# A change to a kernel

A Trainium2 kernel in raw Bass for eight cores. Each change is traced through the code before it is run; then its result is given, and at the end why.

## The inputs

From the reference program:

~~~python
D_MODEL = 4096
BATCH = 4
SEQ = 4096
DEPTH = 1
MIX_WIDTH = D_MODEL
HEAD_DIM = 128
A_WIDTH = MIX_WIDTH // 2
A_HEADS = A_WIDTH // HEAD_DIM
A_KEY_DIM = 128
A_KEY_WIDTH = A_HEADS * A_KEY_DIM
B_WIDTH = MIX_WIDTH - A_WIDTH
B_GROUP_DIM = 128
B_GROUPS = B_WIDTH // B_GROUP_DIM
GMLP_CHUNK = 128
GLA_CHUNK = 64
IN_COLS = 2 * A_KEY_WIDTH + 2 * A_WIDTH + 2 * B_WIDTH
D_FF = ((8 * D_MODEL + 3 * 256 - 1) // (3 * 256)) * 256
PLE_DIM = 256
EPS = 1e-6
kernel_name = "hymba_hgrn2_gmlp_hybrid"
def setup_inputs(seed: int = 0) -> dict:
    key = jax.random.key(seed)
    ks = jax.random.split(key, 20)
    nrm = jax.random.normal
    f32 = jnp.float32
    def gain(k, shape):
        return 1.0 + 0.01 * nrm(k, shape, f32)
    return {
        "x": nrm(ks[0], (BATCH, SEQ, D_MODEL), f32),
        "p": nrm(ks[1], (DEPTH, BATCH, SEQ, PLE_DIM), f32),
        "pre_mix_w": gain(ks[2], (DEPTH, D_MODEL)),
        "w_in": nrm(ks[3], (DEPTH, D_MODEL, IN_COLS), f32) * D_MODEL ** -0.5,
        "lb_param": nrm(ks[4], (DEPTH + 1, A_KEY_WIDTH), f32) * 0.5,
        "a_norm_w": gain(ks[5], (DEPTH, A_WIDTH)),
        "gmlp_ln_w": gain(ks[6], (DEPTH, B_WIDTH)),
        "gmlp_ln_b": 0.01 * nrm(ks[7], (DEPTH, B_WIDTH), f32),
        "w_spatial": nrm(ks[8], (DEPTH, B_GROUPS, GMLP_CHUNK, GMLP_CHUNK), f32) * GMLP_CHUNK ** -0.5,
        "b_spatial": gain(ks[9], (DEPTH, B_GROUPS, GMLP_CHUNK)),
        "w_out": nrm(ks[10], (DEPTH, MIX_WIDTH, D_MODEL), f32) * MIX_WIDTH ** -0.5,
        "post_mix_w": gain(ks[11], (DEPTH, D_MODEL)),
        "pre_ffn_w": gain(ks[12], (DEPTH, D_MODEL)),
        "w_gate": nrm(ks[13], (DEPTH, D_MODEL, D_FF), f32) * D_MODEL ** -0.5,
        "w_up": nrm(ks[14], (DEPTH, D_MODEL, D_FF), f32) * D_MODEL ** -0.5,
        "w_down": nrm(ks[15], (DEPTH, D_FF, D_MODEL), f32) * D_FF ** -0.5,
        "post_ffn_w": gain(ks[16], (DEPTH, D_MODEL)),
        "w_ple": nrm(ks[17], (DEPTH, PLE_DIM, D_MODEL), f32) * PLE_DIM ** -0.5,
        "w_ple_gate": nrm(ks[18], (DEPTH, D_MODEL, D_MODEL), f32) * D_MODEL ** -0.5,
        "post_ple_w": gain(ks[19], (DEPTH, D_MODEL)),
    }
~~~

## The kernel

This version passes the check below. Parts that the changes do not touch are left out, as marked.

~~~python
import numpy as np
import concourse.bass as bass
import concourse.mybir as mybir
from contextlib import ExitStack
from concourse.bass_utils import run_bass_kernel_spmd
F32, BF16 = mybir.dt.float32, mybir.dt.bfloat16
AF = mybir.ActivationFunctionType
ALU = mybir.AluOpType
AX = mybir.AxisListType
D = 4096
KC = 32
T = 1024
# ... lines 13 to 15 left out
NP = NJ // 2
NG = 2 * (NP - 2)
ND = KC // 2
NT = NG + 2 * ND
# ... lines 20 to 23 left out
SIGNALS = {
    "pe": {"setup": "cols resones wt rst bias", "rstd": "hones mones xones fones tones", "proj": "proj", "front": "vT kT",
           "score": "score", "update": "us", "out_a": "o oones", "value": "v", "gmlp": "u z", "mix_out": "out",
           "ramp": "ramp pramp", "mixer": "ga up", "product": "P", "down": "dn", "gate": "pg pl"},
# ... lines 28 to 37 left out
class Count:
    def __init__(self, nc, es, engine):
        self.of, self.n, self.at, self.dry = {}, {}, {}, True
        for name, things in SIGNALS[engine].items():
            sem = es.enter_context(nc.semaphore(f"{engine}_{name}"))
# ... lines 43 to 47 left out
    def inc(self, thing, *key):
        name, sem = self.of[thing]
        self.n[name] = self.n.get(name, 0) + 1
        self.at[(thing,) + key] = self.n[name]
        return sem, 1
    def when(self, thing, *key):
        return self.sem(thing), 0 if self.dry else self.at[(thing,) + key]
class Landings:
    def __init__(self, nc, es, name, n):
        self.sems = [es.enter_context(nc.semaphore(f"{name}_landed{i}")) for i in range(n)]
        self.i, self.at, self.dry = 0, {}, True
    def restart(self):
        self.i, self.dry = 0, False
    def inc(self, *key):
        n = len(self.sems)
        self.at[key] = (self.sems[self.i % n], 16 * (self.i // n + 1))
        self.i += 1
        return self.at[key][0], 16
    def when(self, *key):
        return (self.sems[0], 0) if self.dry else self.at[key]
class Dry:
    def then_inc(self, sem, n):
        return self
# ... lines 71 to 78 left out
    def wait_ge(self, sem, value):
        if self.seen.get(sem.name, 0) < value:
            self.e.wait_ge(sem, value)
            self.seen[sem.name] = value
class Ticks:
# ... lines 84 to 87 left out
    def tick(self, n=1):
        while n and self.todo:
            flow, i = self.todo[0]
            if i == flow.steps:
                self.todo.pop(0)
                continue
# ... lines 94 to 99 left out
def build(NB=2, NPB=2, chunks=CHUNKS):
# ... lines 101 to 108 left out
    w_out = din("w_out", [KC, 128, 4096])
    w_gate = din("w_gate", [NJ, 128, 4096])
    w_up = din("w_up", [NJ, 128, 4096])
    w_down = din("w_down", [KC, 128, NJ * 128])
    w_pg = din("w_pg", [KC, 128, 34 * 128])
    vecs_a = din("vecs_a", [112, 128])
    vecs_b = din("vecs_b", [128, 128])
    lnb_row = din("lnb_row", [1, 2048])
    b_sp = din("b_spatial", [1, 2048])
    w_sp = din("w_spatial", [16, 128, 128])
    y = nc.dram_tensor("y", [NB, 2, KC, 128, 512], F32, kind="ExternalOutput").ap()
    def scratch(name, shape, dt=F32):
        return nc.dram_tensor(name, shape, dt).ap()
    mixd = scratch("mixd", [2, KC, 128, 512])
    x1d = scratch("x1d", [2, KC, 128, 512])
    actd = scratch("actd", [NP, 128, 2048], BF16)
    accd = scratch("accd", [2, KC, 128, 512])
    ffd = scratch("ffd", [2, KC, 128, 512])
    td = scratch("td", [2, KC, 128, 512])
    x2d = scratch("x2d", [2, KC, 128, 512])
    rsd = scratch("rsd", [1, 2048])
    wmtd = scratch("wmtd", [128, 2048], BF16)
    biasd = scratch("biasd", [128, 2048])
    sd = scratch("sd", [128, 2048])
    with ExitStack() as es:
        def sb(name, shape, dt):
            return es.enter_context(nc.sbuf_tensor(name, shape, dt))
        ra_sb = sb("ra", [128, 64 * 512], BF16)
        rb_sb = sb("rb", [128, 64 * 512], BF16)
        wk_sb = sb("wk", [128, 77 * 512], BF16)
        cols = sb("cols", [128, 240], F32)
        lbc = sb("lbc", [128, 16], F32)
        oml = sb("oml", [128, 16], F32)
        ident = sb("ident", [128, 128], BF16)
        onesf = sb("onesf", [128, 128], F32)
        mask64 = sb("mask64", [64, 64], F32)
# ... lines 145 to 151 stand in the diff
            big, o = (ra_sb, 0) if u < 64 else (rb_sb, 64) if u < W0 else (wk_sb, W0)
            ap = big[:, (u - o) * 512:(u - o + n) * 512]
            return ap.bitcast(F32) if dt is F32 else ap
        def W(i):
            return W0 + i
        def R(i):
            return 64 * i
        def F(u):
            return uv(u, 2, F32)
        def slab(r, kc, half):
            return uv(R(r) + kc * 2 + half, 1)
        def pbf(i):
            return psum[i][:].bitcast(BF16)
        Sv = uv(W(69), 8, F32).rearrange("p (h v) -> p h v", v=128)
        identf = uv(W(62), 1, F32)[:, 0:128]
        MA, MB, XA, XB = (F(W(u)) for u in (61, 63, 65, 67))
        MACC, XACC = (MA, MB), (XA, XB)
        AC = [F(W(u)) for u in (44, 46, 73, 75)]
        EV = [F(W(u)) for u in (48, 50, 52, 54, 56, 58, 69, 71, 73, 75)]
        EP = [F(W(u)) for u in (45, 47, 49, 51, 53, 55, 57, 59, 73, 75)]
        anw = cols[:, 96:112]
        def wmix(k):
            return cols[:, k:k + 1]
        def wffn(k):
            return cols[:, 32 + k:33 + k]
        def wpmix(k):
            return cols[:, 112 + k:113 + k]
        def wpffn(k):
            return cols[:, 144 + k:145 + k]
        def wpple(k):
            return cols[:, 176 + k:177 + k]
        def stage(g):
            return 0 if g < NG else 1 + (g - NG) // ND
        def pair(g):
            return (g - NG) % ND
        def plain(g):
            return g >= NG and pair(g) == 0
# ... lines 189 to 191 left out
        def plan(stage, key, ap, u0, nu, nk, ncols):
            wat[stage + key] = len(wseq)
# ... lines 194 to 204 left out
        for bk in range(NB):
# ... lines 206 to 230 left out
            for g in range(NG):
# ... lines 232 to 234 left out
            for g in range(NG, NT):
                j0, nj = chunks[stage(g) - 1]
# ... lines 237 to 253 left out
        def operands(s, bk):
            rh, rc = (NPB + bk) % 2, 1 - (NPB + bk) % 2
            if s == 0:
                return quarters(rc), [sixteen(rh, i) for i in (1, 2, 3, 0)]
            if s == 1:
                return ([sixteen(*a) for a in ((rh, 3), (rh, 1), (rh, 2), (rc, 2))],
                        [sixteen(*a) for a in ((rc, 3), (rc, 0), (rh, 0), (rc, 1))])
            return ([sixteen(*a) for a in ((rh, 1), (rc, 0), (rh, 0), (rh, 2))],
                    [sixteen(*a) for a in ((rc, 3), (rc, 2), (rh, 3), (rc, 1))])
        def weight_sums(g, bk):
            if (g if stage(g) == 0 else g + 1) % 2 == 0:
                return [uv(W(16 + 4 * i), 4).rearrange("p (a n) -> p a n", n=512) for i in range(3)]
            return [operands(stage(g), bk)[0][1][:, 4 * i:4 * i + 4, :] for i in range(3)]
# ... lines 267 to 272 left out
        def wview(i):
            _, u0, nu, nk, ncols = wseq[i]
# ... lines 275 to 312 left out
        for bk in range(NB):
# ... lines 314 to 316 left out
        class Norm1:
# ... lines 318 to 325 left out
            def load(self, q, i):
                half, ps, kc = self.seq[i]
                j = i - len(self.bufs)
                if j >= 0:
                    _, pj, kj = self.seq[j]
                    if pj:
                        q.wait_ge(*dve.when("h", self.s, j))
                    elif kj:
# ... lines 334 to 337 left out
            def sync(self, q, i):
                nb = len(self.bufs)
                if i == 0:
                    self.gates[0](q)
                    for j in range(nb - 1):
                        self.load(q, j)
                i = self.at[i][0]
                if i is not None and i + nb - 1 < len(self.seq):
                    self.load(q, i + nb - 1)
            def scalar(self, q, i):
# ... lines 348 to 359 left out
                elif kc == 0:
# ... lines 361 to 375 left out
            def vector(self, q, i):
# ... lines 377 to 386 left out
                elif ps:
# ... lines 388 to 393 left out
        class Setup:
# ... lines 395 to 399 left out
            def sync(self, q, i):
# ... lines 401 to 406 left out
                elif i == 6:
# ... lines 408 to 414 left out
                elif i == 11:
# ... lines 416 to 424 left out
            def tensor(self, q, i):
# ... lines 426 to 433 left out
                elif i == 5:
# ... lines 435 to 437 left out
                elif 7 <= i <= 10:
# ... lines 439 to 447 left out
            def vector(self, q, i):
# ... lines 449 to 452 left out
                elif 1 <= i <= 4:
                    q.wait_ge(*pe.when("wt", i - 1))
                    q.e.tensor_copy(self.wmt[:, (i - 1) * 512:i * 512], psum[4][:]).then_inc(*dve.inc("wmt", i - 1))
                elif i == 5:
                    q.wait_ge(*pe.when("rst"))
                    q.e.tensor_copy(self.rsc[0:16, 128:256], psum[4][0:16, 0:128]).then_inc(*dve.inc("rsr"))
                elif 7 <= i <= 10:
# ... lines 460 to 462 left out
        class Last:
# ... lines 464 to 467 left out
            def load(self, q, k):
# ... lines 469 to 479 left out
            def sync(self, q, i):
                k = i // 2
                if i == 0:
                    self.sync_gate(q)
                    for j in range(len(self.sets)):
                        self.load(q, j)
                if i % 2:
# ... lines 487 to 489 left out
                    if k + len(self.sets) < KC:
                        self.load(q, k + len(self.sets))
# ... lines 492 to 510 left out
        class Sum1:
# ... lines 512 to 515 left out
            def load(self, q, i):
# ... lines 517 to 522 left out
            def sync(self, q, i):
# ... lines 524 to 529 left out
                if i < len(HALVES):
                    self.load(q, i)
# ... lines 532 to 542 left out
        class Sum2:
# ... lines 544 to 549 left out
            def load(self, q, i):
# ... lines 551 to 560 left out
            def sync(self, q, i):
                n = (i - 1) // 2
                if i == 0:
# ... lines 564 to 568 left out
                    self.load(q, 0)
                    self.load(q, 1)
                elif i % 2:
# ... lines 572 to 575 left out
                elif n + 2 < len(HALVES):
                    self.load(q, n + 2)
# ... lines 578 to 591 left out
        class FinA:
# ... lines 593 to 595 left out
            def load(self, q, k):
# ... lines 597 to 600 left out
            def sync(self, q, i):
                if i == 0:
# ... lines 603 to 609 left out
                    for k in range(5):
                        self.load(q, k)
                else:
# ... lines 613 to 615 left out
                    if k + 5 < KC:
                        self.load(q, k + 5)
# ... lines 618 to 722 left out
        for bk in range(NB - 1):
# ... lines 724 to 730 left out
        def tensor_program(e):
            q = Waits(e)
            bg = Ticks(lambda f, i: f.tensor(q, i))
            def use(*key):
                i = wat[key]
                q.wait_ge(*wl.when(i))
# ... lines 737 to 828 left out
            for bk in range(NB):
# ... lines 830 to 981 left out
                for half in range(2):
                    rb = [take() for _ in first]
# ... lines 984 to 993 left out
                for _, i in first:
# ... lines 995 to 1008 left out
                def product(g, i):
# ... lines 1010 to 1012 left out
                    (b11, b12, b21, b22), (t1, t2, t3, t4) = operands(stage(g), bk)
                    X, Q, Y = psum[g % 2][:], psum[2 + g % 2][:], psum[4 + g % 2][:]
                    if i == 1:
                        if g > 1:
                            q.wait_ge(*dve.when("c", bk, g - 2, 12))
                        out, tok, new = X, b11, True
                    elif i == 7:
# ... lines 1020 to 1022 left out
                        q.wait_ge(*dve.when("T3", bk, stage(g)))
                        out, tok, new = Q, t3, True
                    elif i == 6:
                        q.wait_ge(*act.when("r", bk, g, 1))
                        q.wait_ge(*dve.when("S2", bk, g))
                        q.wait_ge(*dve.when("T2", bk, stage(g)))
                        out, tok, new = X, t2, False
                    elif i == 2:
                        if g > 1:
                            q.wait_ge(*dve.when("c", bk, g - 2, 11))
                        out, tok, new = Y, b21, True
                    elif i == 5:
                        q.wait_ge(*act.when("r", bk, g, 2))
                        q.wait_ge(*dve.when("T1", bk, stage(g)))
                        out, tok, new = X, t1, False
                    elif i == 3:
                        q.wait_ge(*act.when("r", bk, g, 3))
                        q.wait_ge(*dve.when("S4", bk, g))
                        out, tok, new = X, b22, False
                    else:
                        q.wait_ge(*dve.when("c", bk, g, 22))
                        q.wait_ge(*dve.when("T4", bk, stage(g)))
                        out, tok, new = Q, t4, False
                    for k in range(16):
                        if i in (1, 2):
                            w = raw0[:, k + (16 if i == 2 else 0), :]
                        elif i in (7, 4):
                            w = raw1[:, k + (16 if i == 4 else 0), :]
                        else:
                            w = chunk_of({6: s2, 5: s1, 3: s4}[i], k)
                        ins = e.matmul(out, w, tok[:, k, :], start=(new and k == 0), stop=(k == 15), skip_group_check=True)
                    ins.then_inc(*pe.inc("P", bk, g, i))
                    done_with(i0, "P", bk, g, 2)
                    done_with(i1, "P", bk, g, 4)
                def eight(g):
                    raws = [use("mm", bk, "raw", g, v) for v in range(2)]
                    b11, b12, b21, b22 = operands(stage(g), bk)[0]
                    for c, b, lo, hi, seen in ((11, 4 + g % 2, b11, b21, 11), (21, 2 + g % 2, b11, b21, 21),
                                               (12, g % 2, b12, b22, 12), (22, 6, b12, b22, 22)):
                        view, i = raws[c // 10 - 1]
                        if c < 22:
# ... lines 1064 to 1070 stand in the diff
                        done_with(i, "P", bk, g, c)
                product(0, 1)
                for g in range(NT):
                    if plain(g):
                        eight(g)
                        product(g + 1, 1)
                        continue
                    for i in ORDER:
                        if i > 1:
                            product(g, i)
                        elif g + 1 < NT and not plain(g + 1):
                            product(g + 1, 1)
                banks = [6, 7, 4, 5, 0, 1, 2, 3]
                freed[6] = [(dve, "c", bk, NG + ND, 22)]
                for g in (NT - 2, NT - 1):
                    freed[g % 2] = [(dve, "c", bk, g, 12)]
                    freed[2 + g % 2] = [(dve, "c", bk, g, 21)]
                    freed[4 + g % 2] = [(dve, "c", bk, g, 11)]
                j0, nj = chunks[2]
                for d in range(KC):
                    view, i = use("mm", bk, "dn", d)
                    for half in range(2):
                        b = take()
                        bank_of["dn", bk, 2, d, half] = b
                        for k in range(nj):
                            if half and d == KC - 1 and k == nj // 2:
                                stat(MA, "f", 0, (dve, "fsum", bk, 0, KC - 1))
                            if d == 0 and half == 0 and k % 2 == 0:
                                q.wait_ge(*ld.when("act", bk, 3, k // 2))
                            ins = e.matmul(psum[b][:], view[:, k, :], uv(act_unit(bk, k // 2) + 2 * half + k % 2, 1),
                                           start=(k == 0), stop=(k == nj - 1))
                        ins.then_inc(*pe.inc("dn", bk, 2, d, half))
                        give(b, dve, "dn", bk, 2, d, half)
                    done_with(i, "dn", bk, 2, d, 1)
                pT = uv(W(69), 4).rearrange("p (k t) -> p k t", t=1024)
                first = [use("pg", bk, "pg", d) for d in range(RG)]
                def per_layer(view, d, half):
                    b = take()
                    bank_of["pl", bk, d, half] = b
                    q.wait_ge(*wl.when("p", bk))
# ... lines 1111 to 1115 left out
                for half in range(2):
                    rb = [take() for _ in first]
# ... lines 1118 to 1162 left out
        def scalar_program(e):
# ... lines 1164 to 1169 left out
            for half in range(2):
                for k in range(KC):
# ... lines 1172 to 1176 left out
                    else:
                        if k > 3:
                            q.wait_ge(*dve.when("ressum", half, k - 3))
                        elif half:
# ... lines 1181 to 1242 left out
            for bk in range(NB):
# ... lines 1244 to 1274 left out
                for g in range(16):
                    for half in range(2):
# ... lines 1277 to 1279 left out
                        elif bk == 0:
# ... lines 1281 to 1294 left out
                def state(H, c):
# ... lines 1296 to 1300 left out
                    elif H.half:
                        q.wait_ge(*dve.when("S", bk, H.u - 1, 7))
                    elif bk == 0:
# ... lines 1304 to 1357 left out
                        q.wait_ge(*pe.when("out", bk, KC - 1, half))
                    e.activation(slab(rc, k, half), xb, AF.Copy, scale=wffn(k)).then_inc(*act.inc("h2", bk, half, k))
                    e.activation(XACC[half] if k == 0 else mb, xb, AF.Square).then_inc(*act.inc("xsq", bk, half, k))
                for k in range(KC):
                    norm2(0, k)
                    if k == 4:
                        rstd(MB, "m", 1)
                rstd(XA, "x", 0)
                norm2(1, 0)
                norm2(1, 1)
                def first_silu(half):
                    for j in range(RJ):
                        q.wait_ge(*dve.when("rampr", bk, half, 2 * j))
                        e.activation(EV[2 * j], EV[2 * j], AF.Silu).then_inc(*act.inc("rsilu", bk, half, j))
                first_silu(0)
                for k in range(2, KC):
                    norm2(1, k)
                rstd(XB, "x", 1)
                first_silu(1)
                for half in range(2):
                    q.wait_ge(*dve.when("ga", bk, RJ, half))
                    e.activation(EV[2 * half], EV[2 * half], AF.Silu).then_inc(*act.inc("silu", bk, "one", half))
                def partial(g, n, i):
                    q.wait_ge(*pe.when("P", bk, g, i))
                    if g > NG + 1:
                        q.wait_ge(*sto.when("acc", bk, stage(g - 2), *tile_of(g - 2, {1: 11, 2: 21, 3: 22}[n])))
                    elif g > 1:
                        q.wait_ge(*dve.when("a", bk, g // 2 + 1, {1: 11, 2: 21, 3: 22}[n]))
                    else:
                        q.wait_ge(*dve.when("a", bk, "one", 1))
                    if g == 1 and n == 3:
                        q.wait_ge(*sto.when("act", bk, 1))
                    e.activation(EV[4 * (g % 2) + n - 1], psum[g % 2][:], AF.Copy).then_inc(*act.inc("r", bk, g, n))
                def silu(g, quarter, n):
                    if g % 2 == 0 and g < NG:
                        t = EV[n]
# ... lines 1394 to 1404 stand in the diff
                        partial(g + 1, 1, 1)
                    silu(g, 22, 2)
                    silu(g, 12, 3)
                    silu(g, 21, 1)
                for c in (22, 12):
                    q.wait_ge(*sto.when("acc", bk, 2, *tile_of(NT - 1, c)))
                q.wait_ge(*dve.when("cs", bk, NT - 1, 21))
                for i in range(2 * KC):
                    d, half = i // 2, i % 2
                    if i == 2 * KC - 1:
                        rstd(MA, "f", 0)
                    o = F(R(rc) + 2 * d) if half == 0 else EV[i % 6]
                    q.wait_ge(*dve.when("dn", bk, 2, d, half))
                    if i > 5:
                        q.wait_ge(*dve.when("fsum", bk, i % 2, (i - 4) // 2))
                    if d == 0:
                        q.wait_ge(*dve.when("x1", bk, 2 * KC - 1))
                    e.activation(MACC[half] if d == 0 else EV[6 + i % 4], o, AF.Square).then_inc(
                        *act.inc("fsq", bk, half, d))
                rstd(MB, "f", 1)
                n = 0
                def summed(d, half):
                    return dve.when("gsum", bk, d, half) if d else act.when("tsq", bk, half, 0)
                def sigmoid(d, half, pool_):
                    nonlocal n
                    e1, e2 = pool_[n % len(pool_)], pool_[(n + 1) % len(pool_)]
                    n += 2
                    q.wait_ge(*pe.when("pg" if d >= RG else "pramp", *((bk, d, half) if d >= RG else (bk, half))))
                    if (bk, d, half) in reuse:
                        pd, ph = reuse[bk, d, half]
                        q.wait_ge(*sto.when("t", bk, ph, pd))
                        q.wait_ge(*summed(pd, ph))
                    e.activation(e1, psum[bank_of["pg", bk, d, half]][:], AF.Sigmoid).then_inc(*act.inc("sig", bk, d, half))
                    return e1, e2
                def squares_of(d, half, e1, e2):
                    q.wait_ge(*dve.when("gate", bk, d, half))
# ... lines 1441 to 1488 left out
        def vector_program(e):
# ... lines 1490 to 1592 left out
            for bk in range(NB):
# ... lines 1594 to 1653 left out
                    e.tensor_tensor(H.rs, psum[4][:], H.rs, ALU.mult).then_inc(*dve.inc("on", *key))
# ... lines 1655 to 1683 left out
                for j in range(KC):
                    for half in range(2):
# ... lines 1686 to 1695 left out
                        elif half and j == 0:
# ... lines 1697 to 1738 left out
                def weight_sum(g):
# ... lines 1740 to 1745 left out
                    elif g == 1:
                        q.wait_ge(*pe.when("up", bk, RJ, 1))
                    else:
                        q.wait_ge(*pe.when("P", bk, g - 2, 22 if plain(g - 2) else 4))
                    q.wait_ge(*wl.when(i1))
                    e.tensor_tensor(s1, a21, a22, ALU.add).then_inc(*dve.inc("S1", bk, g))
                    q.wait_ge(*wl.when(i0))
# ... lines 1753 to 1757 left out
                (b11, b12, b21, b22), (t1, t2, t3, t4) = operands(0, bk)
                q.wait_ge(*act.when("h2", bk, 1, KC - 1))
                q.wait_ge(*act.when("h2", bk, 0, KC - 1))
                e.tensor_tensor(t1, b12, b11, ALU.subtract).then_inc(*dve.inc("T1", bk, 0))
                q.wait_ge(*pool.when("xsum", bk, 1, KC - 1))
                e.tensor_tensor(t3, b22, b12, ALU.subtract).then_inc(*dve.inc("T3", bk, 0))
                q.wait_ge(*dve.when("T1", bk, 0))
                e.tensor_tensor(t2, b22, t1, ALU.subtract).then_inc(*dve.inc("T2", bk, 0))
# ... lines 1766 to 1784 left out
                e.tensor_tensor(t4, b21, t2, ALU.subtract).then_inc(*dve.inc("T4", bk, 0))
                bg.add(sum1[bk])
                def quarter(g, c, tile, acc, half):
# ... lines 1788 to 1797 left out
                    else:
                        q.wait_ge(*act.when("r", bk, g, tile + 1))
                        e.tensor_tensor(t, ps, t, ALU.add).then_inc(*dve.inc("c", *key))
                        q.wait_ge(*dve.when("c", *key))
                        e.tensor_tensor(t, t, XACC[half], ALU.mult).then_inc(*dve.inc("cs", *key))
                    if g % 2:
                        p = g // 2 + 2
                        if c == 11:
                            q.wait_ge(*sto.when("act", bk, p - 1))
                            if p == 2:
                                q.wait_ge(*sto.when("act", bk, 0))
                        q.wait_ge(*act.when("silu", bk, g - 1, c))
                        q.wait_ge(*dve.when("c" if c == 12 else "cs", *key))
                        e.tensor_tensor(staged(p, c // 10 - 1, half), EV[tile], t, ALU.mult).then_inc(*dve.inc("a", bk, p, c))
                def down_quarter(g, c, tile, acc):
                    key, t, ps = (bk, g, c), EV[4 * (g % 2) + tile], psum[acc][:]
                    if c == 12 or plain(g):
                        if g > NG + 1:
                            q.wait_ge(*sto.when("acc", bk, stage(g - 2), *tile_of(g - 2, c)))
                        else:
                            q.wait_ge(*dve.when("a", bk, NP - 1, c))
                        if stage(g) == 1:
                            e.tensor_copy(t, ps).then_inc(*dve.inc("c", *key))
                        else:
                            q.wait_ge(*ld.when("acc", bk, g, c))
                            e.tensor_tensor(t, ps, AC[tile], ALU.add).then_inc(*dve.inc("c", *key))
                    else:
                        q.wait_ge(*act.when("r", bk, g, tile + 1))
                        e.tensor_tensor(t, ps, t, ALU.add).then_inc(*dve.inc("c", *key))
                        if stage(g) == 2:
                            q.wait_ge(*ld.when("acc", bk, g, c))
                            q.wait_ge(*dve.when("c", *key))
                            e.tensor_tensor(t, t, AC[tile], ALU.add).then_inc(*dve.inc("cs", *key))
                for g in range(NT):
                    if plain(g):
                        weight_sum(g + 1)
                        (b11, b12, b21, b22), (t1, t2, t3, t4) = operands(stage(g), bk)
# ... lines 1835 to 1841 stand in the diff
                        e.tensor_tensor(t2, b22, t1, ALU.subtract).then_inc(*dve.inc("T2", bk, stage(g)))
                        q.wait_ge(*dve.when("T2", bk, stage(g)))
                        e.tensor_tensor(t4, b21, t2, ALU.subtract).then_inc(*dve.inc("T4", bk, stage(g)))
                        for c, tile, b in ((11, 0, 4 + g % 2), (21, 1, 2 + g % 2), (12, 3, g % 2), (22, 2, 6)):
                            q.wait_ge(*pe.when("P", bk, g, c))
                            down_quarter(g, c, tile, b)
                        continue
                    for c, i, tile, b in ((11, 2, 0, 4 + g % 2), (22, 5, 2, 2 + g % 2), (12, 3, 3, g % 2), (21, 4, 1, 2 + g % 2)):
                        q.wait_ge(*pe.when("P", bk, g, i))
                        if stage(g):
                            down_quarter(g, c, tile, b)
                        else:
                            quarter(g, c, tile, b, c % 10 - 1)
                        if c == 22:
                            if g + 1 < NT and not plain(g + 1):
                                weight_sum(g + 1)
                            bg.tick(1)
                    if g == NG - 1:
                        bg.all()
                for c in (11, 22, 12, 21):
                    q.wait_ge(*sto.when("acc", bk, 2, *tile_of(NT - 1, c)))
                stg = EV[0:6]
                for i in range(2 * KC):
                    d, half = i // 2, i % 2
                    t = stg[i % 6]
                    if i == 2 * KC - 1:
                        add_up(0)
                    q.wait_ge(*pe.when("dn", bk, 2, d, half))
                    q.wait_ge(*ld.when("accf", bk, i))
                    o = F(R(rc) + 2 * d) if half == 0 else t
                    e.tensor_tensor(o, psum[bank_of["dn", bk, 2, d, half]][:], t, ALU.add).then_inc(
                        *dve.inc("dn", bk, 2, d, half))
                    if d:
                        todo.append((MACC[half], EV[6 + i % 4], "fsum", "fsq", (bk, half, d - 1) if d > 1 else None,
                                     (bk, half, d)))
                    add_up(2)
                add_up(0)
# ... lines 1879 to 1946 left out
        def pool_program(e):
# ... lines 1948 to 1961 left out
            def load(i):
# ... lines 1963 to 1965 left out
                e.dma_start(out=uv(u0, nu)[:, 0:nk * ncols], in_=ap).then_inc(*wl.inc(i))
            q.wait_ge(*dve.when("ressum", 0, KC - 1))
            for s in range(NPB):
                for n, i in enumerate(stage_w["pre", s]):
                    load(i)
                    if s == 0 and n == 3:
                        setup.gpsimd(q, 0)
            for bk in range(NB):
                rh = (NPB + bk) % 2
                rc = 1 - rh
                for n, i in enumerate(stage_w["vu", bk]):
                    if n == 4 and bk == 0:
                        q.wait_ge(*dve.when("S", "p", NPB * 32 - 1, 3))
                    load(i)
                for i in stage_w["hd", bk]:
                    load(i)
                ring = stage_w["mm", bk]
                raw0 = KC + 2 * RJ + 2
                for n, i in enumerate(ring):
                    if raw0 + 4 <= n < raw0 + 2 * NT and not plain((n - raw0) // 2 - 2):
# ... lines 1986 to 1988 left out
                    elif n == raw0 + 2 * NT:
                        q.wait_ge(*dve.when("S4", bk, NT - 2))
                    elif n == raw0 + 2 * NT + 1:
                        q.wait_ge(*pe.when("P", bk, NT - 1, 4))
                        q.wait_ge(*dve.when("S4", bk, NT - 1))
                    elif n == raw0 + 2 * NT + 3:
                        q.wait_ge(*dve.when("cs", bk, NT - 1, 21))
                    load(i)
# ... lines 1997 to 2005 left out
                for n, i in enumerate(ring[:RG]):
                    if n == RG - 1:
                        q.wait_ge(*pe.when("dn", bk, len(chunks) - 1, KC - 1, 1))
                    load(i)
# ... lines 2010 to 2012 left out
                e.dma_start(out=uv(W(69), 4), in_=pin[bk]).then_inc(*wl.inc("p", bk))
# ... lines 2014 to 2020 left out
                for i in ring[RG:]:
                    load(i)
        def sync_program(e):
# ... lines 2024 to 2039 left out
            for bk in range(NB):
# ... lines 2041 to 2080 left out
                        q.wait_ge(*dve.when("out", bk, j, half))
                        e.dma_start(out=mixd[half, j], in_=o).then_inc(*sto.inc("mix", bk, half, j))
                def x_load(half, k):
                    xb, mb = (EV[k % 8], None) if half == 0 else (
                        F(R(rh) + 32 + 4 * (k % 8)), F(R(rh) + 34 + 4 * (k % 8)))
                    if half == 0:
                        if k > 7:
                            q.wait_ge(*act.when("xsq", bk, 0, k - 8))
                            q.wait_ge(*act.when("h2", bk, 0, k - 8))
                        elif k == 0:
                            q.wait_ge(*dve.when("msum", bk, 0, KC - 1))
                            q.wait_ge(*dve.when("msum", bk, 1, KC - 1))
                            for j in range(KC - 5, KC):
                                q.wait_ge(*sto.when("mix", bk, 1, j))
                    else:
                        if k > 7:
                            q.wait_ge(*act.when("xsq", bk, 1, k - 8))
                            if k > 8:
                                q.wait_ge(*pool.when("xsum", bk, 1, k - 8))
                        else:
                            q.wait_ge(*pool.when("xsum", bk, 0, 17 + 2 * k))
                    e.dma_start(out=xb, in_=x[bk, half, k]).then_inc(*ld.inc("nx", bk, half, k))
                    if half:
                        q.wait_ge(*sto.when("mix", bk, 1, k))
                        e.dma_start(out=mb, in_=mixd[1, k]).then_inc(*ld.inc("nm", bk, k))
                for half in range(2):
                    for k in range(7):
                        x_load(half, k)
                    for k in range(7, KC):
                        x_load(half, k)
                bg.add(sum1[bk])
                def act_store(p):
                    if p < 2:
                        q.wait_ge(*dve.when("ramp", bk, 1, 1))
                    if p:
                        for c in (11, 12, 21, 22) if p > 1 else ():
                            q.wait_ge(*dve.when("a", bk, p, c))
# ... lines 2118 to 2130 stand in the diff
                def acc_load(g, c, tile):
                    d, half = tile_of(g, c)
                    if g == NG + ND:
                        q.wait_ge(*sto.when("x1", bk, 1, KC - 1))
                        q.wait_ge(*sto.when("act", bk, NP - 1))
                    q.wait_ge(*sto.when("acc", bk, 1, d, half))
                    e.dma_start(out=AC[tile], in_=accd[half, d]).then_inc(*ld.inc("acc", bk, g, c))
                def acc_store(g, c, tile):
                    d, half = tile_of(g, c)
                    q.wait_ge(*dve.when("cs" if stage(g) == 2 and c != 12 and not plain(g) else "c", bk, g, c))
                    e.dma_start(out=accd[half, d], in_=EV[4 * (g % 2) + tile]).then_inc(*sto.inc("acc", bk, stage(g), d, half))
                act_store(0)
                act_store(1)
                for g in range(NT):
# ... lines 2145 to 2160 stand in the diff
                            last_act_load(p)
                    if g < NG:
                        if g % 2:
                            act_store(g // 2 + 2)
                        continue
                    tiles = ((11, 0), (21, 1), (12, 3), (22, 2)) if plain(g) else ((11, 0), (22, 2), (12, 3), (21, 1))
                    if g == NG + ND:
                        for c, tile in tiles:
                            acc_load(g, c, tile)
                    for c, tile in tiles:
                        acc_store(g, c, tile)
                        if stage(g) == 2 and g + 1 < NT:
                            acc_load(g + 1, c, tile)
                stg = EV[0:6]
                def last_acc_load(i):
                    d, half = i // 2, i % 2
                    if i == 0:
                        for c in (11, 22, 12, 21):
                            q.wait_ge(*sto.when("acc", bk, 2, *tile_of(NT - 2, c)))
                    elif i in (4, 5):
                        q.wait_ge(*sto.when("acc", bk, 2, *tile_of(NT - 1, 11 if i == 4 else 21)))
                    elif i > 5:
                        dp, hp = (i - 6) // 2, i % 2
                        if hp:
                            q.wait_ge(*sto.when("ff", bk, 1, dp))
                            q.wait_ge(*act.when("fsq", bk, 1, dp))
                        else:
                            q.wait_ge(*dve.when("dn", bk, 2, dp, 0))
                    q.wait_ge(*sto.when("acc", bk, 2, d, half))
                    e.dma_start(out=stg[i % 6], in_=accd[half, d]).then_inc(*ld.inc("accf", bk, i))
                for i in range(4):
                    last_acc_load(i)
                for i in range(2 * KC):
                    d, half = i // 2, i % 2
                    q.wait_ge(*dve.when("dn", bk, 2, d, half))
                    e.dma_start(out=ffd[half, d], in_=F(R(rc) + 2 * d) if half == 0 else stg[i % 6]).then_inc(
# ... lines 2197 to 2199 left out
                def q_load(half, k):
# ... lines 2201 to 2212 left out
                    elif half and k > 7:
                        q.wait_ge(*pool.when("qh", bk, 1, k - 8))
                    elif half:
# ... lines 2216 to 2245 left out
                n = 0
                for d in range(RG, nd):
                    for half in range(2):
                        t_store(d, half, pool_)
                        bg.tick(3 if last else 5)
                bg.all()
                if last:
                    pool_ = EP[6:10]
                    n = 0
                    for half in range(2):
                        for d in range(nd, KC):
                            t_store(d, half, pool_)
                            if half:
                                bg.tick(8)
                        if half == 0:
                            bg.add(fin_a)
                    bg.all()
                    def y_load(k):
                        x2, t = F(R(rh) + 4 * (k % 16)), F(R(rh) + 4 * (k % 16) + 2)
                        if k == 0:
                            q.wait_ge(*pe.when("pg", bk, KC - 1, 1))
                        if k > 15:
                            q.wait_ge(*sto.when("y", bk, 1, k - 16))
                        q.wait_ge(*sto.when("x2", bk, k))
                        e.dma_start(out=x2, in_=x2d[1, k]).then_inc(*ld.inc("fx", bk, k))
                        q.wait_ge(*sto.when("t", bk, 1, k))
                        e.dma_start(out=t, in_=td[1, k]).then_inc(*ld.inc("ft", bk, k))
                    for k in range(16):
                        y_load(k)
                    for k in range(KC):
                        q.wait_ge(*dve.when("fa", bk, 1, k))
                        e.dma_start(out=y[bk, 1, k], in_=F(R(rh) + 4 * (k % 16))).then_inc(*sto.inc("y", bk, 1, k))
                        if k + 16 < KC:
                            y_load(k + 16)
            for b in range(NB):
                for half in range(2):
                    for k in range(KC):
                        q.wait_ge(*sto.when("y", b, half, k))
        programs = (tensor_program, vector_program, scalar_program, pool_program, sync_program)
        counts = (pe, dve, act, pool, wl, ld, sto)
        for program in programs:
            program(Dry())
        for count in counts:
            count.restart()
        @block.tensor
        def _(e):
            tensor_program(e)
        @block.vector
        def _(e):
            vector_program(e)
        @block.scalar
        def _(e):
            scalar_program(e)
        @block.gpsimd
        def _(e):
            pool_program(e)
        @block.sync
        def _(e):
            sync_program(e)
    return nc
def blocks_t(a):
    n = a.shape[0] // T
    return np.ascontiguousarray(a.reshape(n, 2, 512, KC, 128).transpose(0, 1, 3, 4, 2))
def col_blocks(w):
    k, n = w.shape
    return np.ascontiguousarray(w.reshape(k // 128, 128, n // 128, 128).transpose(2, 1, 0, 3)).reshape(n // 128, 128, k)
def make_in_maps(inputs, NB, NPB, ncores, seq):
    g = lambda k: np.ascontiguousarray(np.asarray(inputs[k], dtype=np.float32))
    x = g("x")
    p = g("p")[0]
    w_in = g("w_in")[0]
    vecs_a = np.concatenate([g("pre_mix_w")[0].reshape(32, 128), g("pre_ffn_w")[0].reshape(32, 128),
                             g("lb_param").reshape(32, 128), g("a_norm_w")[0].reshape(16, 128)], 0)
    vecs_b = np.concatenate([g("post_mix_w")[0].reshape(32, 128), g("post_ffn_w")[0].reshape(32, 128),
                             g("post_ple_w")[0].reshape(32, 128), g("gmlp_ln_w")[0].reshape(16, 128),
                             g("gmlp_ln_b")[0].reshape(16, 128)], 0)
    w_v = w_in[:, 10240:].reshape(4, 8, 128, 4, 512).transpose(3, 0, 2, 1, 4)
    shared = {
        "w_in": col_blocks(w_in[:, :10240]), "w_v": np.ascontiguousarray(w_v).reshape(16, 128, 4096),
# ... lines 2325 to 2331 left out
    NT = NB * T
    nhalf = seq // NT
    for c in range(ncores):
        b, hf = divmod(c, nhalf)
        m = dict(shared)
        m["x"] = blocks_t(x[b, hf * NT:(hf + 1) * NT])
        m["p"] = np.ascontiguousarray(p[b, hf * NT:(hf + 1) * NT].reshape(NB, T, 2, 128).transpose(0, 3, 2, 1)
# ... lines 2339 to 2341 left out
        else:
            m["xp"] = blocks_t(x[b, hf * NT - NPB * T:hf * NT])
        maps.append(m)
    return maps
def kernel(**inputs):
    NB, NPB = 2, 2
# ... lines 2348 to 2356 left out
~~~

## The check

Each version is built for the chip and then run in the instruction-level simulator with its race detector on. The run must end, and the outputs must be finite and agree with the reference within bounds. A version can fail by a data race, a semaphore race, a deadlock, NaN or inf, wrong values, a read of memory that it has not written, or a refusal by the build. The simulator fills memory that was never written with NaN and refuses most reads of bytes that still belong to an earlier tile.

## Change 1, to the kernel above

~~~diff
--- before.py
+++ after.py
@@ -145,7 +145,7 @@
         st = sb("st", [128, 112], F32)
         psum = [es.enter_context(nc.psum_tensor(f"ps{i}", [128, 512], F32)) for i in range(8)]
         pe, dve, act, pool = (Count(nc, es, n) for n in ("pe", "dve", "act", "pool"))
-        wl, ld, sto = (Landings(nc, es, n, k) for n, k in (("w", 8), ("load", 40), ("store", 40)))
+        wl, ld, sto, qua = (Landings(nc, es, n, k) for n, k in (("w", 8), ("load", 36), ("store", 40), ("quarter", 4)))
         block = es.enter_context(nc.Block())
         W0 = 128
         def uv(u, n, dt=BF16):
@@ -1064,7 +1064,7 @@
                             q.wait_ge(*dve.when("c", bk, g - 2, seen))
                         for k in range(KC):
                             if k % 16 == 0:
-                                q.wait_ge(*ld.when("act", bk, stage(g), k // 16, c % 10 - 1))
+                                q.wait_ge(*qua.when(bk, stage(g), k // 16, c % 10 - 1))
                             ins = e.matmul(psum[b][:], view[:, k, :], (lo if k < 16 else hi)[:, k % 16, :], start=(k == 0),
                                            stop=(k == KC - 1))
                         ins.then_inc(*pe.inc("P", bk, g, c))
@@ -1394,11 +1394,34 @@
                         q.wait_ge(*dve.when("c" if quarter == 12 else "cs", bk, g, quarter))
                         e.activation(t, t, AF.Silu).then_inc(*act.inc("silu", bk, g, quarter))
                 partial(0, 1, 1)
+                def act_load(s, kh, half, b):
+                    p0 = 16 * (s - 1) + 8 * kh
+                    for p in range(p0, p0 + 8):
+                        q.wait_ge(*sto.when("act", bk, p))
+                    e.dma_start(out=b.rearrange("p (k v) n -> p k (v n)", v=2),
+                                in_=actd[p0:p0 + 8, :, half * 1024:(half + 1) * 1024].rearrange("k p n -> p k n")).then_inc(
+                        *qua.inc(bk, s, kh, half))
                 for g in range(NT):
                     if plain(g):
                         partial(g + 1, 1, 1)
                         continue
                     partial(g, 2, 6)
+                    if g + 1 < NT and plain(g + 1):
+                        n11, n12, n21, n22 = operands(stage(g + 1), bk)[0]
+                        if g == NG - 1:
+                            act_load(1, 0, 0, n11)
+                            act_load(1, 1, 0, n21)
+                            partial(g, 3, 5)
+                            act_load(1, 0, 1, n12)
+                            q.wait_ge(*pe.when("P", bk, g, 3))
+                            act_load(1, 1, 1, n22)
+                        else:
+                            act_load(2, 0, 0, n11)
+                            act_load(2, 1, 0, n21)
+                            act_load(2, 0, 1, n12)
+                            partial(g, 3, 5)
+                            act_load(2, 1, 1, n22)
+                        continue
                     silu(g, 11, 0)
                     partial(g, 3, 5)
                     if g + 1 < NT and not plain(g + 1):
@@ -1835,7 +1858,7 @@
                         q.wait_ge(*pe.when("P", bk, g - 1, 4))
                         for k in range(2):
                             for half in range(2):
-                                q.wait_ge(*ld.when("act", bk, stage(g), k, half))
+                                q.wait_ge(*qua.when(bk, stage(g), k, half))
                         e.tensor_tensor(t1, b12, b11, ALU.subtract).then_inc(*dve.inc("T1", bk, stage(g)))
                         e.tensor_tensor(t3, b22, b12, ALU.subtract).then_inc(*dve.inc("T3", bk, stage(g)))
                         q.wait_ge(*dve.when("T1", bk, stage(g)))
@@ -2118,13 +2141,6 @@
                         if p == 1:
                             q.wait_ge(*dve.when("a", bk, "one", 1))
                     e.dma_start(out=actd[p], in_=uv(W(69 if p == 1 else 73), 4)).then_inc(*sto.inc("act", bk, p))
-                def act_load(s, kh, half, b):
-                    p0 = 16 * (s - 1) + 8 * kh
-                    for p in range(p0, p0 + 8):
-                        q.wait_ge(*sto.when("act", bk, p))
-                    e.dma_start(out=b.rearrange("p (k v) n -> p k (v n)", v=2),
-                                in_=actd[p0:p0 + 8, :, half * 1024:(half + 1) * 1024].rearrange("k p n -> p k n")).then_inc(
-                        *ld.inc("act", bk, s, kh, half))
                 def last_act_load(p):
                     q.wait_ge(*sto.when("act", bk, ND * 2 + p))
                     e.dma_start(out=uv(act_unit(bk, p), 4), in_=actd[ND * 2 + p]).then_inc(*ld.inc("act", bk, 3, p))
@@ -2145,16 +2161,7 @@
                     bg.tick(1)
                     if g == NG - 1:
                         bg.all()
-                    if g + 1 < NT and plain(g + 1):
-                        (b11, b12, b21, b22), _ = operands(stage(g + 1), bk)
-                        for i, kh, half, b in (((7, 0, 0, b11), (6, 1, 0, b21), (5, 0, 1, b12), (3, 1, 1, b22)) if g == NG - 1
-                                               else ((1, 0, 0, b11), (7, 1, 0, b21), (6, 0, 1, b12), (2, 1, 1, b22))):
-                            if i == 1:
-                                q.wait_ge(*pe.when("P", bk, g - 1, 4))
-                            else:
-                                q.wait_ge(*pe.when("P", bk, g, i))
-                            act_load(stage(g + 1), kh, half, b)
-                    elif g == NT - 1:
+                    if g == NT - 1:
                         for p in range(chunks[2][1] // 2):
                             if p % 4 == 0:
                                 q.wait_ge(*pe.when("P", bk, g, (1, 7, 2)[p // 4]))
~~~

### Trace

1. The hunks, in order.
- Semaphores: `ld` shrinks from 40 to 36. A new `Landings` object `qua` gets 4 semaphores, `quarter_landed0..3`. The total stays 40 + 40 + 8.
- Tensor, `eight(g)`: the wait before matmul k = 0 and k = 16 changes from `ld.when("act", bk, stage, k // 16, half)` to `qua.when(bk, stage, k // 16, half)`.
- Scalar: gains `act_load`, a DMA from `actd` into a quarter of the activations, incrementing `qua`. For a g whose successor is plain, four loads are interleaved with `partial(g, 3, 5)`, then `continue`.
- Vector, plain g: four waits change from `ld` to `qua`.
- Sync: `act_load` and the block that called it are removed; the `g == NT - 1` branch remains.

2. Constants. D_FF = ((32768 + 767) // 768) * 256 = 43 * 256 = 11008, so there are 86 column blocks of 128. If NJ is that count, NP = 43, NG = 2 * 41 = 82, ND = 16 and NT = 82 + 32 = 114. `plain(g)` holds for g = 82 and g = 98. The loads are therefore issued at g = 81 (stage 1) and g = 97 (stage 2). Each block makes 8 quarter loads, 16 over two blocks.

3. Does the scalar order still cover the operand reads that the removed block waited for? Removed for g = 81: P(g, 7), P(g, 6), P(g, 5) and P(g, 3) before the loads of b11, b21, b12 and b22. The new order has `partial(g, 2, 6)`, which waits for P(g, 6), before n11 and n21; `partial(g, 3, 5)`, which waits for P(g, 5), before n12; and an explicit `pe.when("P", bk, g, 3)` before n22. P(g, 7) is covered if product 7 precedes product 6 in `ORDER`. All the "P" increments share one semaphore, `"product": "P"`, so a later count implies the earlier ones, and the Trainium skill's TensorE page states that MATMULs start and end in program order. `ORDER` itself is left out, so only that relative position stays unseen.

4. For g = 97 the removed waits were P(g - 1, 4) and P(g, 1) for b11, P(g, 7), P(g, 6) and P(g, 2). Three loads now follow the wait on P(97, 6), and the last follows P(97, 5). P(96, 4) is an earlier increment of the same semaphore. Whether 2 comes before 5 again depends on `ORDER`. Nothing printed contradicts it.

5. Does the `continue` drop work that the other engines wait for? The skipped `silu` calls begin with `if g % 2 == 0 and g < NG`; 81 is odd and 97 exceeds NG, so that printed branch is not taken. The skipped `partial(g + 1, 1, 1)` was guarded by `not plain(g + 1)`. `partial(g, 2, 6)` and `partial(g, 3, 5)` are both still issued. No "r" increment is lost.

6. Could the scalar queue block forever on `sto.when("act", bk, p)`? For stage 1, p runs from 0 to 15, and for stage 2 from 16 to 31. `act_store(p)` is called for p = g // 2 + 2, so p = 31 is stored after g = 59, well before g = 97. Sync's stores depend on vector "a" counts from earlier pairs, not on these loads. No cycle appears.

7. Is the DMA legal from the scalar queue? A DMA issued from ACT is HWDGE, and the source and destination are both bf16, so there is no cast. The access patterns are textually those of the removed function. The destination starts from the tile's partition dim. This is acceptable.

8. Who completes the new name `qua`? `Landings.__init__` sets `self.i, self.at, self.dry = 0, {}, True`. `when` is `return (self.sems[0], 0) if self.dry else self.at[key]`. Only `restart` clears `dry`. The end of `build` prints `counts = (pe, dve, act, pool, wl, ld, sto)` and then `for count in counts: count.restart()`. No hunk touches that tuple, and `qua` is not in it. Question: does anything else clear `dry`? `inc` does not: it fills `at` and advances `i`. So `qua.dry` stays True during the real emission.

9. Emission by hand. In the dry pass, 16 `inc` calls leave `qua.i` = 16. In the real pass the scalar program's first load takes semaphore 16 % 4 = 0 and attaches +16; the increments are real. On the tensor engine at g = 82, c = 11, k = 0, `qua.when(0, 1, 0, 0)` returns `(quarter_landed0, 0)`. In `Waits.wait_ge` the test is `self.seen.get(sem.name, 0) < value`, that is 0 < 0, which is false: no wait is emitted. The same holds at k = 16, for c = 21, 12 and 22, for stage 2, and for the four vector waits.

10. Does some other line order the landing before the reads? In `eight(82)` the remaining printed waits are the raw weights through `use` and `dve.when("c", bk, g - 2, seen)`; those concern weights and PSUM. On the vector engine, `pe.when("P", bk, 81, 4)` concerns the previous products. Neither follows from a quarter load completing. The scalar engine issues the loads and goes on; an "r" increment from `partial(81, 3, 5)` orders at most the issue of n11 and n21. The Trainium skill's DMA page states that only the full increment of 16 says the data has landed. Nothing consumes `quarter_landed*`, so the DMA writes into b11, b21, b12 and b22 are unordered with the matmul reads and with `e.tensor_tensor(t1, b12, b11, ALU.subtract)`.

11. The last case: at g = 98 the pattern repeats with stage 2, again with zero values, as it does in block 1. The write-after-read side, in steps 3 and 4, is separately kept by real `pe` waits.

12. Does the shrink of `ld` to 36 matter on its own? Its rotation changes, since eight entries per block leave the sequence, and `at` is recomputed. Whether 36 outstanding loads could share a semaphore depends on lines left out. It is not needed for the finding.

13. Weighing. The build has nothing to refuse: a value of 0 simply suppresses the wait. With no wait there is no deadlock and no ambiguous wait on `qua`. The unordered DMA write against the PE and vector reads exists on every schedule, first met at g = 82 of block 0, and the race detector is expected to report it before outputs are compared; stale activations would only be a consequence. The forecast is a data race on the activation quarters.

Verdict before the run: it fails with a data race (chance of passing: 3 in 100).

### Result

The version failed with a data race.

~~~text
RaceCondition: Single-core race (core 0)
READ(ra) without proper synchronization with prior op WRITE(ra) that updates quarter_landed0 to 16, but this READ only waited on quarter_landed0 >= 0. The prior op is SDMA packets on HWDGE queue of Activation (qActDynamicHW) engines 0,1,2,3,4,5,6,7,8,9,10,11,12,13,14,15 (#0 on engine 0).
Prior Instruction I-86708 : ACT DMACopy out=[dt.bfloat16@ra_set+24576:[[32768, 128], [1024, 8], [1, 1024]]] in=[dt.bfloat16@actd_set:[[2048, 128], [262144, 8], [1, 1024]]] queue=qActDynamicHW mode=Copy oob_is_err=True cce_op=AluOpType.bypass single_packet=False ant_dge_precooked=True  update:S[quarter_landed0]+=16
Current Instruction I-27050 :  PE Matmult out=[dt.float32@ps4_set:[[512, 128], [1, 512]]] in=[dt.bfloat16@ra_set+24576:[[32768, 128], [1, 512]], dt.bfloat16@wk_set:[[39424, 128], [1, 128]]] start_tensor_calc=True stop_tensor_calc=False tile_size=(128, 128) tile_position=(0, 0) 
~~~

## Trying a fix

Steps 8 to 10 found this. The printed `counts` tuple lacks `qua`, so `dry` stays True and every wait gets value 0. The message shows it: the PE read from `ra` at 24576, b11 of `eight(82)` into `ps4`, waited on `quarter_landed0 >= 0`, while the ACT DMA raises it to 16. A repair must restart `qua` with the other counters.

~~~diff
--- before.py
+++ after.py
@@ -2290,5 +2290,5 @@
                         q.wait_ge(*sto.when("y", b, half, k))
         programs = (tensor_program, vector_program, scalar_program, pool_program, sync_program)
-        counts = (pe, dve, act, pool, wl, ld, sto)
+        counts = (pe, dve, act, pool, wl, ld, sto, qua)
         for program in programs:
             program(Dry())
~~~

After the restart, the first loads get count 16 and `when` returns the recorded counts, so both PE and DVE wait for the quarters they read. Reuse of each of the four semaphores comes after products that depend on the earlier waits. The remaining risks are the rotation of `ld` over 36 semaphores and the places of products 7 and 2 in the left-out `ORDER`; both look likely to hold, so a pass is expected. Chance of passing: 88 in 100.

The patched version passed the check.

The pass confirms that restarting `qua` makes the waits on the quarter loads real, and that the left-out `ORDER` and the 36 `ld` semaphores hold in the simulator; the tries call both likely, since they rest on left-out lines. The patched version was not run on a chip. The patch cures the fault for the PE and the DVE reads alike and gives up no part of the change. No other printed place needs mending.

## Why change 1 failed

The deciding rule, from the Trainium skill's DMA page, is that only the full increment of 16 says the data has landed. Before the change the same reads waited on `ld`, which stands in `counts` and so is restarted before the real emission. A chip could be harmed too, since no printed line orders these reads otherwise. Not run on a chip.

The trace in hindsight. Steps 8 to 10 decided it, and they hold. The recounts hold: 86 column blocks, NP 43, NG 82, NT 114, plain g at 82 and 98, and 16 loads. The message gives no g, but it bears out g = 82 of block 0: the DMA reads `actd` from offset 0, which is `act_load(1, 0, 0, n11)`, and writes `ra` at 24576 = 3 * 16 * 512, which fits `(rh, 3)` with `rh` = 0 if the left-out `sixteen` counts in sixteens of units. Steps 3 and 4 rested on the left-out `ORDER`, step 12 on left-out `ld` uses, and step 2 on NJ being 86. The pass of the patched version settles, for the simulator, the doubts about `ORDER` and the 36 `ld` semaphores. Step 4 is false in one item: for g = 97 the removed block did not wait for P(g, 1) before b11. Under `if i == 1:` it waited only for P(g - 1, 4), and the `else` branch waited for P(g, i) before each of the other three loads. The slip does not touch the finding.

To carry over. When a change adds a semaphore-counting object to a kernel that runs its programs once dry and once for real, check that the object is in the list that is restarted between the two; otherwise its waits keep the dry value 0 and are dropped.
